# A change to a kernel

A Trainium2 kernel in Tile for eight cores. Each change is traced through the code before it is run; then its result is given, and at the end why.

## The inputs

From the reference program:

~~~python
D_MODEL = 1024
BATCH = 1
SEQ = 2048
DEPTH = 2
EPS = 1e-6
D_LRU = 384
LRU_HEADS = 6
LRU_HEAD_DIM = D_LRU // LRU_HEADS
CONV_WIDTH = 4
LRU_C = 8.0
MLA_HEADS = 6
QK_NOPE_DIM = 64
QK_ROPE_DIM = 32
V_HEAD_DIM = 64
D_MLA = MLA_HEADS * V_HEAD_DIM
Q_LORA_RANK = 384
KV_LORA_RANK = 256
ROPE_BASE = 10000.0
Q_BLOCK = 128
POOL_WINDOWS = (2, 4, 8, 16)
POOL_GROUP_DIM = 64
D_POOL = POOL_GROUP_DIM * len(POOL_WINDOWS)
D_MIX = D_LRU + D_MLA + D_POOL
IN_SIZES = (D_LRU, D_LRU, Q_LORA_RANK, KV_LORA_RANK, QK_ROPE_DIM, D_MLA, D_POOL, D_POOL)
D_IN = sum(IN_SIZES)
kernel_name = "hybrid_lru_mla_pool_trunk"
_drawn_inputs = setup_float32
def setup_float32(seed: int = 0) -> dict:
    key = jax.random.key(0)
    ks = jax.random.split(key, 20)
    def nrm(k, shape, scale):
        return scale * jax.random.normal(k, shape, jnp.float32)
    u = jax.random.uniform(ks[9], (DEPTH, D_LRU), jnp.float32, minval=0.9, maxval=0.999)
    s = u ** (1.0 / LRU_C)
    lru_lambda = jnp.log(s) - jnp.log1p(-s)
    return {
        "x": nrm(ks[0], (BATCH, SEQ, D_MODEL), 1.0),
        "norm_g": 1.0 + nrm(ks[1], (DEPTH, D_MODEL), 0.02),
        "w_in": nrm(ks[2], (DEPTH, D_MODEL, D_IN), D_MODEL ** -0.5),
        "conv_w": nrm(ks[3], (DEPTH, CONV_WIDTH, D_LRU), CONV_WIDTH ** -0.5),
        "conv_b": nrm(ks[4], (DEPTH, D_LRU), 0.01),
        "w_rg": nrm(ks[5], (DEPTH, LRU_HEADS, LRU_HEAD_DIM, LRU_HEAD_DIM), LRU_HEAD_DIM ** -0.5),
        "b_rg": nrm(ks[6], (DEPTH, D_LRU), 0.01),
        "w_ig": nrm(ks[7], (DEPTH, LRU_HEADS, LRU_HEAD_DIM, LRU_HEAD_DIM), LRU_HEAD_DIM ** -0.5),
        "b_ig": nrm(ks[8], (DEPTH, D_LRU), 0.01),
        "lru_lambda": lru_lambda,
        "q_norm_g": 1.0 + nrm(ks[10], (DEPTH, Q_LORA_RANK), 0.02),
        "w_uq": nrm(ks[11], (DEPTH, Q_LORA_RANK, MLA_HEADS * (QK_NOPE_DIM + QK_ROPE_DIM)), Q_LORA_RANK ** -0.5),
        "kv_norm_g": 1.0 + nrm(ks[12], (DEPTH, KV_LORA_RANK), 0.02),
        "w_ukv": nrm(ks[13], (DEPTH, KV_LORA_RANK, MLA_HEADS * (QK_NOPE_DIM + V_HEAD_DIM)), KV_LORA_RANK ** -0.5),
        "w_pool": nrm(ks[14], (DEPTH, len(POOL_WINDOWS), POOL_GROUP_DIM, POOL_GROUP_DIM), POOL_GROUP_DIM ** -0.5),
        "pool_scale": 1.0 + nrm(ks[15], (DEPTH, D_POOL), 0.1),
        "w_out": nrm(ks[16], (DEPTH, D_MIX, D_MODEL), D_MIX ** -0.5),
        "final_norm_g": 1.0 + nrm(ks[17], (D_MODEL,), 0.02),
    }
def setup_float32(seed=0):
    import zlib
    import numpy as np
    out = dict(_drawn_inputs(seed))
    spreads = {}
    factors = {'norm_g': 3.911,
     'b_rg': 8.0,
     'b_ig': 8.0,
     'q_norm_g': 8.0,
     'kv_norm_g': 8.0,
     'final_norm_g': 2.876}
    for name, (base, spread) in spreads.items():
        noise = np.random.default_rng([zlib.crc32(name.encode()), seed]).standard_normal(out[name].shape)
        drawn = base * np.exp(spread * noise) if base else spread * noise
        out[name] = __import__('jax').numpy.asarray(drawn.astype(out[name].dtype))
    for name, factor in factors.items():
        out[name] = (out[name] * factor).astype(out[name].dtype)
    return out
def setup_inputs():
    return {k: jnp.asarray(v).astype(jnp.bfloat16) for k, v in setup_float32(0).items()}
~~~

## The kernel

This version passes the check below.

~~~python
import numpy as np
import concourse.bass as bass
from concourse import mybir
from concourse.replica_groups import get_cc_xor_peer_info
F32 = mybir.dt.float32
BF = mybir.dt.bfloat16
H16 = mybir.dt.float16
R32 = mybir.dt.float32r
ALU = mybir.AluOpType
AF = mybir.ActivationFunctionType
AX = mybir.AxisListType
G8 = [list(range(8))]
EPS = 1e-6
NEG = -1.0e30
SC = 96.0 ** -0.5
def input_shard_spec():
    return {"x": (None, ("core_a", "core_b", "hbm"), None)}
def _tables():
    pos = np.arange(2048, dtype=np.float64)
    inv = 10000.0 ** (-np.arange(0, 32, 2, dtype=np.float64) / 32)
    ang = inv[:, None] * pos[None, :]
    c, s = np.cos(ang), np.sin(ang)
    trig = np.concatenate([c, c, s, s], 0).astype(np.float32)
    rl, r = np.divmod(np.arange(128), 32)
    rk, kap = np.divmod(np.arange(1024), 256)
    d1 = (256 * (rk[None, :] - 3 + rl[:, None]) + kap[None, :] - r[:, None]).astype(np.float32)
    hh, rr = np.divmod(np.arange(64), 32)
    d2 = (128 * hh[None, :] + np.arange(128)[:, None] - rr[None, :]).astype(np.float32)
    thr = np.tile(32.0 * np.arange(8, dtype=np.float32)[None, :], (128, 1))
    ic = np.zeros((128, 2, 2048), np.float32)
    for g, w in enumerate((2, 4, 8, 16)):
        ic[64 * (g % 2):64 * (g % 2) + 64, g // 2, :] = 1.0 / np.minimum(np.arange(1, 2049), w)
    misc = np.concatenate([np.eye(128, dtype=np.float32), thr, d2], 1)
    return trig, d1.astype(np.float16), ic, misc, np.ones((1, 12288), np.float16)
def kernel(tc, ins, outs):
    nc = tc.nc
    out = outs[0]
    trig_d, d1_d, ic_d, misc_d, ones_d = [nc.inline_tensor(t, name="ctab%d" % i) for i, t in enumerate(_tables())]
    pid = nc.partition_id()
    V, A, T, P, SY = nc.vector, nc.scalar, nc.tensor, nc.gpsimd, nc.sync
    with (
        tc.sbuf_pool(name="const", bufs=1) as cp,
        tc.sbuf_pool(name="wts", bufs=1) as wp,
        tc.sbuf_pool(name="act", bufs=1) as ap,
        tc.sbuf_pool(name="dbl", bufs=2) as dp,
        tc.psum_pool(name="ps", bufs=2) as pp,
        tc.manual_schedule(),
    ):
        def psA(shape, dt=F32, name="psA"):
            return pp.tile(shape, dt, name=name, tag="A")
        def psB(shape, dt=F32, name="psB"):
            return pp.tile(shape, dt, name=name, tag="B", bufs=3)
        def psC(shape, dt=F32, name="psC"):
            return pp.tile(shape, dt, name=name, tag="C", bufs=1)
        def load_g(src, nm):
            g = cp.tile([128, 1024], BF, name=nm, tag="gbc")
            A.dma_start(out=g[:], in_=src.broadcast_to([128, 1024]))
            return g
        def w_tiles(l):
            w = {}
            w["r"] = wp.tile([128, 8, 704], R32, name="wr%d" % l, tag="wr")
            w["in"] = wp.tile([128, 8, 1664], BF, name="win%d" % l, tag="win")
            w["ukv"] = wp.tile([128, 2, 2, 6, 64], R32, name="ukv%d" % l, tag="ukv")
            w["uqa"] = wp.tile([128, 3, 6, 128], R32, name="uqa%d" % l, tag="uqa")
            for nm, nt in (("rg", 3), ("ig", 3), ("pl", 2)):
                w[nm] = wp.tile([128, nt, 128], BF, name="%s%d" % (nm, l), tag=nm)
            return w
        def win_src(l):
            return ins["w_in"][l].rearrange("(k p) n -> p k n", p=128)
        def load_win(w, l):
            src = win_src(l)
            SY.dma_start(out=w["in"][:, :, 0:384], in_=src[:, :, 0:384])
            SY.dma_start(out=w["in"][:, :, 1152:1664], in_=src[:, :, 1824:2336])
            SY.dma_start(out=w["in"][:, :, 384:768], in_=src[:, :, 384:768])
            if l == 1:
                load_gb(w, l, SY)
        def load_gb(w, l, e):
            e.dma_start(out=w["in"][:, :, 768:1152], in_=win_src(l)[:, :, 1440:1824])
        def load_bd(w, l):
            for nm, key in (("rg", "w_rg"), ("ig", "w_ig"), ("pl", "w_pool")):
                v = ins[key][l].rearrange("(t two) i j -> two i t j", two=2)
                SY.dma_start(out=w[nm][0:64, :, 0:64], in_=v[0])
                SY.dma_start(out=w[nm][64:128, :, 64:128], in_=v[1])
        def rot_r(w, e):
            e.tensor_scalar(w["r"][:, :, 288:304], w["r"][:, :, 272:288], -1.0, None, op0=ALU.mult)
            e.tensor_copy(w["r"][:, :, 304:320], w["r"][:, :, 256:272])
        def rot_q(w, e):
            u = w["uqa"]
            for k in range(3):
                e.tensor_scalar(u[:, k, :, 96:112], u[:, k, :, 80:96], -1.0, None, op0=ALU.mult)
                e.tensor_copy(u[:, k, :, 112:128], u[:, k, :, 64:80])
        W = w_tiles(0)
        xb = ap.tile([128, 2, 1024], BF, name="xb", tag="PB1")
        stg = cp.tile([128, 12288], BF, name="stg", tag="Kg")
        s_ckv = stg[:, 0:2304].rearrange("p (k n) -> p k n", k=8)
        s_cq = stg[:, 2304:5376].rearrange("p (k n) -> p k n", k=8)
        s_ukv = stg[:, 5376:6912].rearrange("p (k n) -> p k n", k=2)
        s_uq = stg[:, 6912:8640].rearrange("p (k n) -> p k n", k=3)
        misc = cp.tile([128, 200], F32, name="misc")
        trig = cp.tile([128, 256], F32, name="trig")
        pv = ap.tile([128, 384], BF, name="pv", tag="qs")
        src0 = win_src(0)
        warm = ap.tile([128, 512], BF, name="warm", tag="PBx")
        V.memset(warm[:], 0.0)
        V.memset(pv[:], 0.0)
        A.preload_act_table_set("natural_log_exp_and_others")
        SY.dma_start(out=xb[:, 0, :], in_=ins["x"][0, 0:128, :])
        gl = load_g(ins["norm_g"][0:1, :], "g0")
        SY.dma_start(out=xb[:, 1, :], in_=ins["x"][0, 128:256, :])
        A.dma_start(out=misc[:], in_=misc_d[:, :])
        SY.dma_start(out=s_ckv, in_=src0[:, :, 1152:1440])
        SY.dma_start(out=s_cq, in_=src0[:, :, 768:1152])
        SY.dma_start(out=pv[0:8, :], in_=ins["conv_w"].rearrange("l k d -> (l k) d"))
        for j, (nm, n) in enumerate((("conv_b", 384), ("b_rg", 384), ("b_ig", 384), ("lru_lambda", 384), ("q_norm_g", 384), ("kv_norm_g", 256), ("pool_scale", 256))):
            SY.dma_start(out=pv[8 + 2 * j:10 + 2 * j, 0:n], in_=ins[nm][:, :])
        P.dma_start(out=trig[64:128, :], in_=trig_d[:, bass.ds(pid * 256, 256)])
        SY.dma_start(out=s_ukv, in_=ins["w_ukv"][0].rearrange("(k p) n -> p k n", p=128))
        SY.dma_start(out=s_uq, in_=ins["w_uq"][0].rearrange("(k p) n -> p k n", p=128))
        load_win(W, 0)
        for nm in ("rg", "ig", "pl"):
            P.memset(W[nm][:], 0.0)
        load_bd(W, 0)
        d1 = cp.tile([128, 1024], H16, name="d1", tag="mask1")
        SY.dma_start(out=d1[:], in_=d1_d[:, :])
        ic = cp.tile([128, 2, 256], F32, name="ic")
        epsc = cp.tile([128, 1], F32, name="epsc")
        V.memset(epsc[:], EPS)
        lnq = cp.tile([128, 1], F32, name="lnq")
        V.memset(lnq[:], float(np.log(0.25)))
        onesr = cp.tile([128, 128], R32, name="onesr")
        onesf = ap.tile([128, 128], F32, name="onesf", tag="PB0")
        V.memset(onesf[:], 1.0)
        V.tensor_copy(onesr[:], onesf[:])
        ident = cp.tile([128, 128], BF, name="ident")
        identr = cp.tile([128, 128], R32, name="identr")
        ident16 = cp.tile([128, 128], H16, name="ident16")
        V.tensor_copy(identr[:], misc[:, 0:128])
        def warm_up(n):
            for i in range(n):
                wps = psA([128, 512])
                T.matmul(wps[:], warm[:, 0:128], warm[:], start=True, stop=True)
        warm_up(12)
        xres = cp.tile([128, 2, 1024], F32, name="xres")
        Vg = cp.tile([128, 8, 2, 390], H16, name="Vg")
        Vs = cp.tile([128, 2, 6, 65], H16, name="Vs")
        P.memset(Vs[:, :, :, 64:65], 2.0)
        halo = cp.tile([128, 9, 40], F32, name="halo")
        P.memset(halo[:, 0:1, :], 0.0)
        Hc = cp.tile([128, 3, 9], F32, name="Hc")
        P.memset(Hc[:, :, 0:1], 0.0)
        hs = ap.tile([128, 40], F32, name="hs")
        P.memset(hs[:, 39:40], 0.0)
        def rsq(dst, src, n, tmp):
            A.activation(tmp, src, AF.Ln, scale=1.0 / n, bias=epsc[:, 0:1])
            A.activation(dst, tmp, AF.Exp, scale=-0.5)
        def stats(src):
            junk = ap.tile([128, 1024], BF, name="junk", tag="Ks")
            st = dp.tile([128, 4], F32, name="st")
            A.activation(junk[:], src, AF.Square, accum_out=st[:, 0:1])
            rsq(st[:, 2:3], st[:, 0:1], 1024, st[:, 1:2])
            return st
        def scale(src, st, dst_dt, nm):
            o = dp.tile([128, 1024], dst_dt, name=nm, tag="xn")
            V.scalar_tensor_tensor(o[:], src, st[:, 2:3], gl[:], op0=ALU.mult, op1=ALU.mult)
            return o
        def spin_src():
            return W["in"]
        def spin(n):
            wps = psC([128, 512])
            for i in range(n):
                T.matmul(wps[:], ident[:], spin_src()[:, 0, 0:512], start=True, stop=True)
        pvT = cp.tile([128, 3, 32], F32, name="pvT")
        def vec(j, l, t):
            return pvT[:, t, (8 + 2 * j + l):(8 + 2 * j + l) + 1]
        sp4 = cp.tile([128, 3, 2], F32, name="sp4")
        sp8 = cp.tile([128, 3, 2], F32, name="sp8")
        hb = cp.tile([128, 3, 4], F32, name="hb")
        hps = cp.tile([128, 3, 2], F32, name="hps")
        mask1 = d1[:].bitcast(BF)
        mask2 = cp.tile([128, 2, 32], BF, name="mask2")
        def setup_vec():
            q = psC([128, 3, 128], BF)
            for t in range(3):
                T.transpose(q[:, t, :], pv[:, 128 * t:128 * t + 128], ident[:])
            V.tensor_copy(pvT[:], q[:, :, 0:32])
        diag = cp.tile([128, 4, 3, 128], BF, name="diag")
        def build_diag(l, e):
            for k in range(4):
                for t in range(3):
                    e.tensor_scalar(diag[:, k, t, :], ident[:], pvT[:, t, 4 * l + k:4 * l + k + 1], None, op0=ALU.mult)
        def setup_rest():
            lam = pvT[:, :, 14:16]
            nl = cp.tile([128, 3, 2], F32, name="nl")
            rl_ = cp.tile([128, 3, 2], F32, name="rl_")
            V.tensor_scalar(rl_[:], lam, -1.0, 0.0, op0=ALU.mult, op1=ALU.max)
            V.scalar_tensor_tensor(nl[:], rl_[:], 2.0, lam, op0=ALU.mult, op1=ALU.add)
            A.activation(nl[:], nl[:], AF.Exp, scale=-1.0)
            A.activation(nl[:], nl[:], AF.Ln, bias=1.0)
            V.tensor_tensor(rl_[:], rl_[:], nl[:], op=ALU.add)
            V.tensor_scalar(sp4[:], rl_[:], -4.0, None, op0=ALU.mult)
            V.tensor_scalar(sp8[:], rl_[:], -8.0, None, op0=ALU.mult)
            V.tensor_scalar(hb[:], pvT[:, :, 10:14], 0.5, None, op0=ALU.mult)
            V.tensor_scalar(hps[:], pvT[:, :, 20:22], 0.5, None, op0=ALU.mult)
        def setup_masks():
            thr = cp.tile([128, 1], F32, name="thr")
            V.tensor_copy(thr[:], misc[:, 128:136][:, bass.ds(pid, 1)])
            V.tensor_scalar(mask1, d1[:], thr[:, 0:1], NEG, op0=ALU.is_gt, op1=ALU.mult)
            V.tensor_scalar(mask2[:].rearrange("p a b -> p (a b)"), misc[:, 136:200], thr[:, 0:1], NEG, op0=ALU.is_gt, op1=ALU.mult)
        xns = {}
        def out_mm(po_, hf, ks, first, last):
            for i, k in enumerate(ks):
                for n in range(2):
                    T.matmul(po_[:, 512 * n:512 * n + 512], yy[:, k, 128 * hf:128 * hf + 128], wo[:, k, 512 * n:512 * n + 512], start=(first and i == 0), stop=(last and i == len(ks) - 1))
        Kg = None
        for l in range(2):
            win, wr = W["in"], W["r"]
            hT = ap.tile([128, 8, 256], H16, name="hT", tag="hTy")
            hr = ap.tile([128, 8, 256], R32, name="hr", tag="T8")
            def front(hf):
                xn = xns[hf]
                for kk in range(2):
                    q = psB([128, 4, 128], R32)
                    for k in range(4):
                        T.transpose(q[:, k, :], xn[:, 128 * (4 * kk + k):128 * (4 * kk + k + 1)], identr[:])
                    hv = hr[:, 4 * kk:4 * kk + 4, 128 * hf:128 * hf + 128]
                    (V.tensor_copy if kk == 0 else A.copy)(hv, q[:])
                    P.tensor_copy(hT[:, 4 * kk:4 * kk + 4, 128 * hf:128 * hf + 128], hv)
            def proj(ps, off, c0=0, n=256):
                for k in range(8):
                    T.matmul(ps, win[:, k, off:off + 128], hT[:, k, c0:c0 + n], start=(k == 0), stop=(k == 7))
            def projr(dst, off, c0, n):
                for k in range(8):
                    T.matmul(dst, wr[:, k, off:off + 128], hr[:, k, c0:c0 + n], start=(k == 0), stop=(k == 7))
            if l == 0:
                sts = [stats(xb[:, hf, :]) for hf in range(2)]
                xns[0] = scale(xb[:, 0, :], sts[0], R32, "xn")
                xns[1] = scale(xb[:, 1, :], sts[1], R32, "xn")
                front(0)
                front(1)
                A.copy(wr[:, 4:8, 0:288], s_ckv[:, 4:8])
                V.tensor_copy(wr[:, 0:4, 0:288], s_ckv[:, 0:4])
                rot_r(W, V)
                V.tensor_copy(ident[:], misc[:, 0:128])
                V.tensor_copy(ident16[:], misc[:, 0:128])
                A.copy(wr[:, 0:4, 320:704], s_cq[:, 0:4])
                V.tensor_copy(wr[:, 4:8, 320:704], s_cq[:, 4:8])
                P.dma_start(out=ic[:], in_=ic_d[:, :, bass.ds(pid * 256, 256)])
                for k in range(2):
                    for tw in range(2):
                        P.tensor_copy(W["ukv"][:, k, tw], s_ukv[:, k].rearrange("p (h two d) -> p two h d", two=2, d=64)[:, tw])
                for k in range(3):
                    P.tensor_copy(W["uqa"][:, k, :, 0:96], s_uq[:, k].rearrange("p (h d) -> p h d", d=96))
                rot_q(W, P)
                setup_vec()
                build_diag(0, V)
                setup_rest()
            else:
                front(0)
                xns[1] = scale(xres[:, 1, :], sts[1], R32, "xn")
                spin(8)
                pza = psA([128, 3, 256])
                for t in range(3):
                    proj(pza[:, t, 0:128], 128 * t, 0, 128)
                pzc = psC([128, 2, 256])
                for t in range(2):
                    proj(pzc[:, t, 0:128], 1152 + 128 * t, 0, 128)
                front(1)
            pkv = psB([128, 2, 256])
            pkr = psB([128, 256])
            for t in range(2):
                projr(pkv[:, t, :], 128 * t, 0, 256)
            projr(pkr[:], 192, 0, 256)
            if l == 0:
                Kg = cp.tile([97, 8, 6, 256], H16, name="Kg", tag="Kg")
                SY.dma_start(out=Kg[96:97].rearrange("p a b c -> p (a b c)"), in_=ones_d[:, :])
            qr = ap.tile([96, 8, 6, 32], H16, name="qr")
            cg = ap.tile([128, 8, 6], F32, name="cg")
            cm = tc.collective(replica_groups=G8, shared_outs=[halo[:, 1:9, :], Kg[0:96], Vg[:], qr[:]], sems=4, stream="in")
            cc = cm.__enter__()
            sqk = ap.tile([128, 2, 256], R32, name="sqk", tag="PBx")
            A.activation(sqk[:], pkv[:], AF.Square)
            pcq = psA([128, 3, 256])
            projr(pcq[:, 0, :], 320, 0, 256)
            pst = psB([128, 2, 256])
            pss, psq = pst[:, 0, :], pst[:, 1, :]
            for t in range(2):
                T.matmul(pss, onesr[:], sqk[:, t, :], start=(t == 0), stop=(t == 1))
            for t in range(1, 3):
                projr(pcq[:, t, :], 320 + 128 * t, 0, 256)
            KT = ap.tile([128, 5, 256], F32, name="KT", tag="PB0")
            krt, tmpk, skv = KT[:, 0], KT[:, 1], KT[:, 2]
            rsq(skv, pss, 256, tmpk)
            Ks = ap.tile([96, 6, 256], H16, name="Ks", tag="Ks")
            V.tensor_tensor(krt[64:128, :], pkr[64:128, :], trig[64:128, :], op=ALU.mult)
            V.tensor_tensor(Ks[64:96, 0, :], krt[64:96, :], krt[96:128, :], op=ALU.add)
            P.tensor_copy(Ks[64:96, 1:6, :], Ks[64:96, 0:1, :].broadcast_to([32, 5, 256]))
            ckn = ap.tile([128, 2, 256], R32, name="ckn", tag="ckn")
            for t in range(2):
                V.scalar_tensor_tensor(ckn[:, t, :], pkv[:, t, :], vec(5, l, t), skv, op0=ALU.mult, op1=ALU.mult)
            pka = psB([128, 2, 256])
            pkb = psB([128, 256])
            for hp in range(3):
                pk = pka[:, hp, :] if hp < 2 else pkb[:]
                for k in range(2):
                    T.matmul(pk, W["ukv"][:, k, 0, 2 * hp:2 * hp + 2, :].rearrange("p h d -> p (h d)"), ckn[:, k, :], start=(k == 0), stop=(k == 1))
                A.copy(Ks[0:64, 2 * hp, :], pk[0:64, :])
                V.tensor_copy(Ks[0:64, 2 * hp + 1, :], pk[64:128, :])
            i1 = cc.remote_dma_broadcast_einops(Kg[0:96].rearrange("p r h t -> p r (h t)"), Ks[:].rearrange("p h t -> p (h t)"), remote_sem=cc.sems[1], repeat="R p f -> S p R f")
            cc.wait_inc(cc.sems[1], i1, acquire=[Kg[0:96]])
            if l == 0:
                load_gb(W, 0, P)
                setup_masks()
            sqq = ap.tile([128, 3, 256], R32, name="sqq", tag="qs")
            A.activation(sqq[:], pcq[:], AF.Square)
            v3 = lambda a: a.rearrange("p (a b) -> p a b", a=3)
            Z = ap.tile([128, 1700], F32, name="Z", tag="T8")
            hl = v3(Z[:, 0:768])
            zae = Z[:, 768:1158].bitcast(H16).rearrange("p (a b) -> p a b", a=3)
            zce = Z[:, 1158:1700].rearrange("p (a b) -> p a b", a=2)
            c0 = 128 * l
            if l == 0:
                pza = psA([128, 3, 256])
                pzc = psC([128, 2, 256])
            def za_mm(ts):
                for t in ts:
                    proj(pza[:, t, c0:256], 128 * t, c0, 256 - c0)
            def zc_mm():
                for t in range(2):
                    proj(pzc[:, t, c0:256], 1152 + 128 * t, c0, 256 - c0)
            def v_mm():
                for hf in range(2):
                    pvv = psB([128, 6, 64])
                    for k in range(2):
                        T.matmul(pvv[:], ckn[:, k, 128 * hf:128 * hf + 128], W["ukv"][:, k, 1], start=(k == 0), stop=(k == 1))
                    A.copy(Vs[:, hf, :, 0:64], pvv[:])
            def q_lat():
                sq_ = ap.tile([128, 256], F32, name="sq_", tag="PBx")
                rsq(sq_[:], psq, 384, tmpk)
                cqg = ap.tile([128, 3, 256], R32, name="cqg", tag="cqg")
                for t in range(3):
                    V.scalar_tensor_tensor(cqg[:, t, :], pcq[:, t, :], vec(4, l, t), sq_[:], op0=ALU.mult, op1=ALU.mult)
                return cqg
            za_mm((0,) if l == 0 else (0, 1, 2))
            for t in range(3):
                T.matmul(psq, onesr[:], sqq[:, t, :], start=(t == 0), stop=(t == 2))
            cqg = q_lat()
            if l == 0:
                za_mm((1, 2))
                A.copy(zae[:, :, 3:259], pza[:])
            else:
                A.copy(zae[:, :, 3:259], pza[:])
                zc_mm()
                A.copy(zce[:, :, 15:271], pzc[:])
                v_mm()
            pga = psA([128, 768])
            if l == 1:
                proj(pga[:, 0:256], 384)
            qs = ap.tile([96, 8, 6, 32], H16, name="qs", tag="qs")
            qrt = [KT[:, 3:5], ap.tile([128, 2, 256], F32, name="qrt", tag="PBx"), KT[:, 1:3]]
            def rope_add(hp, e):
                e.tensor_tensor(qs[64:96, :, 2 * hp:2 * hp + 2, :].rearrange("p s j r -> p j s r"), qrt[hp][64:96].rearrange("p j (s r) -> p j s r", r=32), qrt[hp][96:128].rearrange("p j (s r) -> p j s r", r=32), op=ALU.add)
            for hp in range(3):
                pq = psB([128, 2, 256])
                for j in range(2):
                    for k in range(3):
                        T.matmul(pq[:, j, :], W["uqa"][:, k, 2 * hp + j, :], cqg[:, k, :], start=(k == 0), stop=(k == 2))
                for j in range(2):
                    A.copy(qs[0:64, :, 2 * hp + j, :], pq[0:64, j, :].rearrange("p (s r) -> p s r", r=32))
                V.tensor_tensor(qrt[hp][64:128], pq[64:128], trig[64:128, :].unsqueeze(1).broadcast_to([64, 2, 256]), op=ALU.mult)
                if hp == 1:
                    rope_add(0, V)
            rope_add(1, V)
            rope_add(2, V)
            if l == 0:
                zc_mm()
                A.copy(zce[:, :, 15:271], pzc[:])
                v_mm()
            P.tensor_copy(hs[:, 0:9].rearrange("p (a b) -> p a b", b=3), zae[:, :, 256:259])
            P.tensor_copy(hs[:, 9:39].rearrange("p (a b) -> p a b", b=15), zce[:, :, 256:271])
            i1 = cc.remote_dma_broadcast_einops(halo[:, 1:9, :], hs[:], remote_sem=cc.sems[0], repeat="R p f -> S p R f")
            cc.wait_inc(cc.sems[0], i1, acquire=[halo[:, 1:9, :]])
            i1 = cc.remote_dma_broadcast_einops(qr[:].rearrange("p r h t -> p r (h t)"), qs[:].rearrange("p s h t -> p s (h t)"), remote_sem=cc.sems[3], rearrange="R p S f -> S p R f")
            cc.wait_inc(cc.sems[3], i1, acquire=[qr[:]])
            i2 = cc.remote_dma_broadcast_einops(Vg[:].rearrange("p r a f -> p r (a f)"), Vs[:].rearrange("p a h d -> p (a h d)"), remote_sem=cc.sems[2], repeat="R p f -> S p R f")
            cc.wait_inc(cc.sems[2], i2, acquire=[Vg[:]])
            if l == 0:
                for hf in range(2):
                    P.tensor_copy(xres[:, hf, :], xb[:, hf, :])
                Wn = w_tiles(1)
                src1 = win_src(1)
                P.dma_start(out=Wn["r"][:, :, 0:288], in_=src1[:, :, 1152:1440])
                P.dma_start(out=Wn["r"][:, :, 320:704], in_=src1[:, :, 768:1152])
                us = ins["w_ukv"][1].rearrange("(k p) (h two d) -> p k two h d", p=128, two=2, d=64)
                for k in range(2):
                    for tw in range(2):
                        P.dma_start(out=Wn["ukv"][:, k, tw], in_=us[:, k, tw])
                us = ins["w_uq"][1].rearrange("(k p) (h d) -> p k h d", p=128, d=96)
                for k in range(3):
                    P.dma_start(out=Wn["uqa"][:, k, :, 0:96], in_=us[:, k])
            for t in range(l, 3):
                proj(pga[:, 256 * t:256 * t + 256], 384 + 128 * t)
            LA = ap.tile([128, 1536], F32, name="LA", tag="PB0")
            LB = ap.tile([128, 1536], F32, name="LB", tag="PB1")
            thr_, thi = v3(LA[:, 0:768]), v3(LA[:, 768:1536])
            al, a2 = v3(LB[:, 0:768]), v3(LB[:, 768:1536])
            P.tensor_copy(zce[:, :, 0:15], halo[:, bass.ds(pid, 1), 9:39].rearrange("p o (a b) -> p (o a) b", b=15))
            SP0 = ap.tile([128, 1152], F32, name="SP0", tag="P0")
            SP1 = ap.tile([128, 1152], F32, name="SP1", tag="P1")
            s2 = SP0[:, 0:540].rearrange("p (a b) -> p a b", a=2)
            s4 = SP0[:, 540:1076].rearrange("p (a b) -> p a b", a=2)
            pm = SP1[:, 0:512].rearrange("p (a b) -> p a b", a=2)
            s8, s16 = SP1[:, 512:776], SP1[:, 776:1032]
            P.tensor_tensor(s2, zce[:, :, 1:271], zce[:, :, 0:270], op=ALU.add)
            P.tensor_tensor(s4, s2[:, :, 2:270], s2[:, :, 0:268], op=ALU.add)
            P.tensor_tensor(s8, s4[:, 1, 4:268], s4[:, 1, 0:264], op=ALU.add)
            P.tensor_tensor(s16[64:128, :], s8[64:128, 8:264], s8[64:128, 0:256], op=ALU.add)
            P.tensor_tensor(pm[0:64, 0, :], s2[0:64, 0, 14:270], ic[0:64, 0, :], op=ALU.mult)
            P.tensor_tensor(pm[64:128, 0, :], s4[64:128, 0, 12:268], ic[64:128, 0, :], op=ALU.mult)
            P.tensor_tensor(pm[0:64, 1, :], s8[0:64, 8:264], ic[0:64, 1, :], op=ALU.mult)
            P.tensor_tensor(pm[64:128, 1, :], s16[64:128, :], ic[64:128, 1, :], op=ALU.mult)
            pb = ap.tile([128, 2, 256], H16, name="pb", tag="ckn")
            P.tensor_tensor(pb[:], pm, zce[:, :, 15:271], op=ALU.subtract)
            def gate_mm(off, nt, ps):
                pg = ps([128, nt * 256])
                for t in range(nt):
                    proj(pg[:, 256 * t:256 * t + 256], off + 128 * t)
                return pg
            def gate_tanh(pg, nt):
                th = dp.tile([128, 768], H16, name="thg", tag="xn")
                A.activation(th[:, 0:nt * 256], pg[:], AF.Tanh, scale=0.5)
                return th
            def gate_mul(pg, th, sg):
                n = pg.shape[-1]
                V.scalar_tensor_tensor(sg.rearrange("p a b -> p (a b)"), th[:, 0:n], 1.0, pg[:], op0=ALU.add, op1=ALU.mult)
            sga = ap.tile([128, 3, 256], H16, name="sga")
            sgb = ap.tile([128, 3, 256], H16, name="sgb")
            sgc = ap.tile([128, 2, 256], H16, name="sgc")
            A.preload_act_table_set("exp_and_others")
            tga = gate_tanh(pga, 3)
            gate_mul(pga, tga, sga[:])
            pgc = gate_mm(1408, 2, psC)
            tgc = gate_tanh(pgc, 2)
            V.tensor_copy(zae[:, :, 0:3], halo[:, bass.ds(pid, 1), 0:9].rearrange("p o (a b) -> p (o a) b", b=3))
            gate_mul(pgc, tgc, sgc[:])
            xa = ap.tile([128, 3, 256], H16, name="xa")
            sth = ap.tile([128, 3], F32, name="sth")
            def gate_b():
                pgb = gate_mm(768, 3, psA)
                tgb = gate_tanh(pgb, 3)
                gate_mul(pgb, tgb, sgb[:])
            def conv():
                pcv = [psB([128, 2, 256]), psB([128, 256])]
                for t in range(3):
                    pc = pcv[0][:, t, :] if t < 2 else pcv[1][:]
                    for k in range(4):
                        T.matmul(pc, diag[:, k, t, :], zae[:, t, k:k + 256], start=(k == 0), stop=(k == 3))
                    A.activation(xa[:, t, :], pc, AF.Identity, bias=vec(0, l, t))
            def ri():
                for t in range(3):
                    pri = psB([128, 2, 256])
                    for i_, nm in enumerate(("rg", "ig")):
                        T.matmul(pri[:, i_, :], W[nm][:, t, :], xa[:, t, :], start=True, stop=True)
                    A.activation(thr_[:, t, :], pri[:, 0, :], AF.Tanh, scale=0.5, bias=hb[:, t, l:l + 1], accum_out=sth[:, t:t + 1])
                    A.activation(thi[:, t, :], pri[:, 1, :], AF.Tanh, scale=0.5, bias=hb[:, t, 2 + l:3 + l])
            cs = ap.tile([128, 6], F32, name="cs")
            q2 = ap.tile([97, 6, 256], H16, name="q2", tag="cqg")
            V.tensor_copy(q2[0:96].rearrange("p h (a b) -> p h a b", b=32), qr[:, ::-1].rearrange("p a h b -> p h a b"))
            if l == 0:
                load_win(Wn, 1)
                wo = wp.tile([128, 8, 1024], BF, name="wo0", tag="wo")
                SY.dma_start(out=wo[:], in_=ins["w_out"][0].rearrange("(k p) n -> p k n", p=128))
            yy = ap.tile([128, 8, 256], H16, name="y", tag="hTy")
            def lru_in():
                V.scalar_tensor_tensor(thi, thi, 1.0, a2, op0=ALU.add, op1=ALU.mult)
            def lru_body():
                for t in range(3):
                    V.tensor_tensor_scan(hl[:, t, :], al[:, t, :], thi[:, t, :], 0.0, op0=ALU.mult, op1=ALU.add)
                V.tensor_copy(cs[:, 3:6], hl[:, :, 255])
            def lru_tail():
                for t in range(3):
                    V.tensor_tensor_scan(Hc[:, t, 1:9], cg[:, :, t], cg[:, :, 3 + t], 0.0, op0=ALU.mult, op1=ALU.add)
                hin = ap.tile([128, 3], F32, name="hin")
                V.tensor_copy(hin[:].unsqueeze(2), Hc[:, :, bass.ds(pid, 1)])
                for t in range(3):
                    V.tensor_tensor_scan(hl[:, t, :], al[:, t, :], thi[:, t, :], hin[:, t:t + 1], op0=ALU.mult, op1=ALU.add)
                P.tensor_tensor(yy[:, 0:3, :], hl, sga[:], op=ALU.mult)
            def pool_tail():
                ppl = psB([128, 2, 256])
                for t in range(2):
                    T.matmul(ppl[:, t, :], W["pl"][:, t, :], pb[:, t, :], start=True, stop=True)
                for t in range(2):
                    V.scalar_tensor_tensor(yy[:, 6 + t, :], ppl[:, t, :], hps[:, t, l:l + 1], sgc[:, t, :], op0=ALU.mult, op1=ALU.mult)
            mx = ap.tile([128, 6, 2], H16, name="mx")
            m3 = ap.tile([128, 6, 4], F32, name="m3")
            def s1(h, c):
                s = psA([128, 1024])
                c0 = 128 if c == 0 else 0
                r0 = 4 if c == 2 else 0
                for b in range(2):
                    T.matmul(s[:, 512 * b:512 * b + 512], q2[0:96, h, c0:c0 + 128], Kg[0:96, r0 + 2 * b:r0 + 2 * b + 2, h, :], start=True, stop=True)
                if c == 1:
                    V.tensor_reduce(m3[:, h, 1:2], s[:], axis=AX.X, op=ALU.max)
                else:
                    jk = ap.tile([128, 1024], BF, name="jk", tag="Ks")
                    V.tensor_tensor_reduce(jk[:], s[:], mask1, op0=ALU.add, op1=ALU.max, scale=1.0, scalar=NEG, accum_out=m3[:, h, c:c + 1])
                if c == 0:
                    V.tensor_copy(mx[:, h, 1:2], m3[:, h, 0:1])
                if c == 2:
                    V.tensor_tensor(mx[:, h, 0:1], m3[:, h, 1:2], m3[:, h, 2:3], op=ALU.max)
            def mt(h):
                pm_ = psB([128, 256])
                for hf in range(2):
                    T.matmul(pm_[96:97, 128 * hf:128 * hf + 128], mx[:, h, hf:hf + 1], ident[:], start=True, stop=True)
                A.activation(q2[96:97, h, :], pm_[96:97, :], AF.Copy, scale=-1.0)
            banks = ((0,), (1, 7), (2, 6), (3, 5), (4,))
            offs, o_ = {}, 0
            for bk in banks:
                for r in bk:
                    offs[r] = o_
                    o_ += 2 * (256 - 32 * r)
            def s2_(h, k):
                s = psB([128, 512])
                base = offs[banks[k][0]]
                end = base
                for i, r in enumerate(banks[k]):
                    w_ = 256 - 32 * r
                    v = s[:, offs[r] - base:offs[r] - base + 2 * w_].rearrange("p (a b) -> p a b", a=2)
                    for hh in range(2):
                        T.matmul(v[:, hh, :], Kg[:, r, h, 128 * hh:128 * hh + 128], q2[:, h, 0:w_], start=(hh == 0), stop=False)
                    T.matmul(v[:, :, w_ - 32:w_], ident[:], mask2[:], start=False, stop=True)
                    end += 2 * w_
                A.activation(Pb[h % 2][:, base:end], s[:, 0:end - base], AF.Exp, scale=SC)
            def pv_(h, po, hf):
                nr = 8 if hf == 0 else 4
                order = [0] + list(range(2, 2 * nr)) + [1]
                for b in order:
                    r, hh = b // 2, b % 2
                    w_ = 256 - 32 * r
                    c0 = offs[r] + hh * w_ + 128 * hf
                    m = min(128, w_ - 128 * hf)
                    T.matmul(po[0:m, hf, h % 2, :], Pb[h % 2][:, c0:c0 + m], Vg[:, r, hh, 65 * h:65 * h + 65], start=(b == 0), stop=(b == 1))
            def fin_pair(hp, po):
                rl = dp.tile([128, 2, 2, 1], F32, name="rl")
                V.reciprocal(rl[:], po[:, :, :, 64:65])
                on = dp.tile([128, 2, 2, 64], H16, name="on")
                V.tensor_tensor(on[:], po[:, :, :, 0:64], rl[:].broadcast_to([128, 2, 2, 64]), op=ALU.mult)
                return on
            def send_pair(hp, on):
                pt = psB([128, 8, 32], H16)
                for hf in range(2):
                    T.transpose(pt[:, 4 * hf:4 * hf + 4, :].rearrange("p a b -> p (a b)"), on[:, hf].rearrange("p a b -> p (a b)"), ident16[:])
                A.copy(osb[:, hp, ::-1], pt[:])
                i1 = cc.remote_dma_broadcast_einops(orc[:, hp], osb[:, hp], remote_sem=cc.sems[hp], rearrange="R p S f -> S p R f")
                cc.wait_inc(cc.sems[hp], i1, acquire=[orc[:, hp]])
            def recv_pair(hp):
                V.tensor_tensor(yy[:, 3 + hp, :], orc[:, hp].rearrange("p s r -> p (s r)"), sgb[:, hp, :], op=ALU.mult)
            conv()
            s1(0, 0)
            ri()
            s1(0, 1)
            gate_b()
            for t in range(3):
                A.activation(a2[:, t, :], thr_[:, t, :], AF.Exp, scale=sp8[:, t, l:l + 1], bias=sp8[:, t, l:l + 1])
            V.tensor_scalar(a2, a2, 1.0, -1e-18, op0=ALU.subtract, op1=ALU.min)
            V.tensor_scalar(sth[:], sth[:], 256.0, None, op0=ALU.add)
            V.tensor_tensor(sth[:], sth[:], sp4[:, :, l], op=ALU.mult)
            A.preload_act_table_set("natural_log_exp_and_others")
            A.activation(a2, a2, AF.Ln, scale=-1.0)
            A.activation(a2, a2, AF.Exp, scale=0.5, bias=lnq[:, 0:1])
            P.tensor_tensor(a2, a2, xa[:], op=ALU.mult)
            for t in range(3):
                A.activation(al[:, t, :], thr_[:, t, :], AF.Exp, scale=sp4[:, t, l:l + 1], bias=sp4[:, t, l:l + 1])
            A.activation(cs[:, 0:3], sth[:], AF.Exp)
            spin(3)
            s1(0, 2)
            spin(3)
            s1(1, 0)
            spin(3)
            mt(0)
            s1(1, 1)
            spin(3)
            s1(1, 2)
            Pb = [ap.tile([128, 2304], H16, name="Pb%d" % i, tag="P%d" % i) for i in range(2)]
            gl = load_g(ins["norm_g"][1:2, :] if l == 0 else ins["final_norm_g"][:].unsqueeze(0), "g%d" % (l + 1))
            def load_next():
                for nm in ("rg", "ig", "pl"):
                    P.memset(Wn[nm][:], 0.0)
                load_bd(Wn, 1)
                rot_r(Wn, P)
                rot_q(Wn, P)
                build_diag(1, P)
            po = None
            ons = {}
            stream = [(h, c) for h in range(2, 6) for c in range(3)]
            slots = ((0, 1, 3), (0, 1, 3), (0, 2), (0, 2), (0, 1), ())
            for h in range(6):
                if h >= 1 and h % 2 == 1:
                    po = psC([128, 2, 2, 65])
                for k in range(5):
                    s2_(h, k)
                    if k == 2 and h >= 1:
                        pv_(h - 1, po, 0)
                    if k in slots[h]:
                        s1(*stream.pop(0))
                    if k == 2 and h % 2 == 1 and h >= 3:
                        send_pair((h - 3) // 2, ons[(h - 3) // 2])
                    if k == 3 and h == 1:
                        pool_tail()
                        osb = ap.tile([128, 3, 8, 32], H16, name="osb", tag="ckn")
                    if (k == 3 and h < 3) or (k == 4 and h in (3, 4)):
                        mt(h + 1)
                if h >= 1:
                    pv_(h - 1, po, 1)
                    if h % 2 == 0:
                        ons[(h - 1) // 2] = fin_pair((h - 1) // 2, po)
                if h == 1:
                    cm.__exit__(None, None, None)
                    orc = ap.tile([128, 3, 8, 32], H16, name="orc")
                    souts = [orc[:], cg[:]]
                    if l == 1:
                        fin = [wp.tile([128, 8, 1024], BF, name="fin%d" % i, tag=("win", "wr")[i]) for i in range(2)]
                        souts += [fin[0][:], fin[1][:]]
                    cm = tc.collective(replica_groups=G8, shared_outs=souts, sems=4 + 5 * l, stream="out")
                    cc = cm.__enter__()
                    if l == 0:
                        load_next()
                    lru_in()
                if h == 2:
                    lru_body()
                    i1 = cc.remote_dma_broadcast_einops(cg[:], cs[:], remote_sem=cc.sems[3], repeat="R p f -> S p R f")
                    cc.wait_inc(cc.sems[3], i1, acquire=[cg[:]])
                if h == 4:
                    lru_tail()
            for hf in range(2):
                pv_(5, po, hf)
            on2 = fin_pair(2, po)
            for hp in range(2):
                recv_pair(hp)
            pos = [psA([128, 1024]), None]
            out_mm(pos[0], 0, (6, 7, 3, 0, 1, 2), True, False)
            send_pair(2, on2)
            out_mm(pos[0], 0, (4,), False, False)
            pos[1] = psA([128, 1024])
            out_mm(pos[1], 1, (0, 1, 2, 6), True, False)
            recv_pair(2)
            xsrc = [xres[:, hf, :] for hf in range(2)]
            out_mm(pos[0], 0, (5,), False, True)
            V.tensor_tensor(xres[:, 0, :], pos[0][:], xsrc[0], op=ALU.add)
            sts = [stats(xres[:, 0, :]), None]
            out_mm(pos[1], 1, (7, 3, 4, 5), False, True)
            if l == 0:
                V.tensor_tensor(xres[:, 1, :], pos[1][:], xsrc[1], op=ALU.add)
                sts[1] = stats(xres[:, 1, :])
                W = Wn
                xns[0] = scale(xres[:, 0, :], sts[0], R32, "xn")
                spin(12)
                cm.__exit__(None, None, None)
                wo = wp.tile([128, 8, 1024], BF, name="wo1", tag="wo")
                SY.dma_start(out=wo[:], in_=ins["w_out"][1].rearrange("(k p) n -> p k n", p=128))
        ov = out[0].rearrange("(r a p) d -> a p r d", a=2, p=128)
        for hf in range(2):
            if hf == 1:
                V.tensor_tensor(xres[:, 1, :], pos[1][:], xsrc[1], op=ALU.add)
                sts[1] = stats(xres[:, 1, :])
            fo = dp.tile([128, 1024], BF, name="fo", tag="xn")
            pieces = ((0, 256), (256, 512), (512, 1024)) if hf == 0 else ((0, 512), (512, 1024))
            for n, (a, b) in enumerate(pieces):
                sem = cc.sems[4 + 3 * hf + n]
                fv = fin[hf][:].rearrange("p a b -> p (a b)")[:, 8 * a:8 * b].rearrange("p (r c) -> p r c", r=8)
                V.scalar_tensor_tensor(fo[:, a:b], xres[:, hf, a:b], sts[hf][:, 2:3], gl[:, a:b], op0=ALU.mult, op1=ALU.mult)
                for arm in tc.SwitchCoreId([mybir.EngineType.Pool, mybir.EngineType.SP], n=128):
                    rank = arm.logical % 8
                    if rank == 0:
                        SY.dma_start(out=ov[hf, :, 0, a:b], in_=fo[:, a:b])
                        cc.wait_inc(sem, 80, acquire=[fv])
                        SY.dma_start(out=ov[hf, :, 1:8, a:b], in_=fv[:, 1:8, :])
                    else:
                        peer = get_cc_xor_peer_info(arm.logical, rank)
                        cc.remote_dma(fv[:, rank, :], fo[:, a:b], remote_sem=sem, pid=peer.peer_pid, routing_id=peer.peer_routing_id, dma_engine_mask=peer.peer_dma_mask)
        cm.__exit__(None, None, None)
~~~

## The check

Each version is built for the chip and then run in the instruction-level simulator with its race detector on. The run must end, and the outputs must be finite and agree with the reference within bounds. A version can fail by a data race, a semaphore race, a deadlock, NaN or inf, wrong values, a read of memory that it has not written, or a refusal by the build. The simulator fills memory that was never written with NaN and refuses most reads of bytes that still belong to an earlier tile. Tile gives a tile its slot at its first write; tiles of one tag take their slots in the order in which the code first writes them, while other ready work may be reordered; a deadlock over slots is found when the kernel is built.

## Change 1, to the kernel above

~~~diff
--- before.py
+++ after.py
@@ -224,7 +224,7 @@
                         T.transpose(q[:, k, :], xn[:, 128 * (4 * kk + k):128 * (4 * kk + k + 1)], identr[:])
                     hv = hr[:, 4 * kk:4 * kk + 4, 128 * hf:128 * hf + 128]
                     (V.tensor_copy if kk == 0 else A.copy)(hv, q[:])
-                    P.tensor_copy(hT[:, 4 * kk:4 * kk + 4, 128 * hf:128 * hf + 128], hv)
+                    (P.tensor_copy if kk == 0 or l == 0 else A.copy)(hT[:, 4 * kk:4 * kk + 4, 128 * hf:128 * hf + 128], hv)
             def proj(ps, off, c0=0, n=256):
                 for k in range(8):
                     T.matmul(ps, win[:, k, off:off + 128], hT[:, k, c0:c0 + n], start=(k == 0), stop=(k == 7))
@@ -237,6 +237,7 @@
                 xns[1] = scale(xb[:, 1, :], sts[1], R32, "xn")
                 front(0)
                 front(1)
+                warm_up(6)
                 A.copy(wr[:, 4:8, 0:288], s_ckv[:, 4:8])
                 V.tensor_copy(wr[:, 0:4, 0:288], s_ckv[:, 0:4])
                 rot_r(W, V)
@@ -251,26 +252,26 @@
                 for k in range(3):
                     P.tensor_copy(W["uqa"][:, k, :, 0:96], s_uq[:, k].rearrange("p (h d) -> p h d", d=96))
                 rot_q(W, P)
-                setup_vec()
-                build_diag(0, V)
-                setup_rest()
             else:
                 front(0)
                 xns[1] = scale(xres[:, 1, :], sts[1], R32, "xn")
-                spin(8)
+                spin(4)
                 pza = psA([128, 3, 256])
                 for t in range(3):
                     proj(pza[:, t, 0:128], 128 * t, 0, 128)
+                front(1)
                 pzc = psC([128, 2, 256])
                 for t in range(2):
                     proj(pzc[:, t, 0:128], 1152 + 128 * t, 0, 128)
-                front(1)
             pkv = psB([128, 2, 256])
             pkr = psB([128, 256])
             for t in range(2):
                 projr(pkv[:, t, :], 128 * t, 0, 256)
             projr(pkr[:], 192, 0, 256)
             if l == 0:
+                setup_vec()
+                build_diag(0, V)
+                setup_rest()
                 Kg = cp.tile([97, 8, 6, 256], H16, name="Kg", tag="Kg")
                 SY.dma_start(out=Kg[96:97].rearrange("p a b c -> p (a b c)"), in_=ones_d[:, :])
             qr = ap.tile([96, 8, 6, 32], H16, name="qr")
@@ -280,12 +281,11 @@
             sqk = ap.tile([128, 2, 256], R32, name="sqk", tag="PBx")
             A.activation(sqk[:], pkv[:], AF.Square)
             pcq = psA([128, 3, 256])
-            projr(pcq[:, 0, :], 320, 0, 256)
             pst = psB([128, 2, 256])
             pss, psq = pst[:, 0, :], pst[:, 1, :]
             for t in range(2):
                 T.matmul(pss, onesr[:], sqk[:, t, :], start=(t == 0), stop=(t == 1))
-            for t in range(1, 3):
+            for t in range(2):
                 projr(pcq[:, t, :], 320 + 128 * t, 0, 256)
             KT = ap.tile([128, 5, 256], F32, name="KT", tag="PB0")
             krt, tmpk, skv = KT[:, 0], KT[:, 1], KT[:, 2]
@@ -303,8 +303,11 @@
                 pk = pka[:, hp, :] if hp < 2 else pkb[:]
                 for k in range(2):
                     T.matmul(pk, W["ukv"][:, k, 0, 2 * hp:2 * hp + 2, :].rearrange("p h d -> p (h d)"), ckn[:, k, :], start=(k == 0), stop=(k == 1))
+            for hp in range(3):
+                pk = pka[:, hp, :] if hp < 2 else pkb[:]
                 A.copy(Ks[0:64, 2 * hp, :], pk[0:64, :])
                 V.tensor_copy(Ks[0:64, 2 * hp + 1, :], pk[64:128, :])
+            projr(pcq[:, 2, :], 320 + 256, 0, 256)
             i1 = cc.remote_dma_broadcast_einops(Kg[0:96].rearrange("p r h t -> p r (h t)"), Ks[:].rearrange("p h t -> p (h t)"), remote_sem=cc.sems[1], repeat="R p f -> S p R f")
             cc.wait_inc(cc.sems[1], i1, acquire=[Kg[0:96]])
             if l == 0:
@@ -454,6 +457,8 @@
                     pc = pcv[0][:, t, :] if t < 2 else pcv[1][:]
                     for k in range(4):
                         T.matmul(pc, diag[:, k, t, :], zae[:, t, k:k + 256], start=(k == 0), stop=(k == 3))
+                for t in range(3):
+                    pc = pcv[0][:, t, :] if t < 2 else pcv[1][:]
                     A.activation(xa[:, t, :], pc, AF.Identity, bias=vec(0, l, t))
             def ri():
                 for t in range(3):
@@ -513,32 +518,37 @@
                     T.matmul(pm_[96:97, 128 * hf:128 * hf + 128], mx[:, h, hf:hf + 1], ident[:], start=True, stop=True)
                 A.activation(q2[96:97, h, :], pm_[96:97, :], AF.Copy, scale=-1.0)
             banks = ((0,), (1, 7), (2, 6), (3, 5), (4,))
-            offs, o_ = {}, 0
+            offs, po_, pw, o_ = {}, {}, {}, 0
             for bk in banks:
+                oo = 0
                 for r in bk:
-                    offs[r] = o_
-                    o_ += 2 * (256 - 32 * r)
+                    offs[r] = oo
+                    oo += 2 * (256 - 32 * r)
+            for r in range(8):
+                pw[r] = {2: 194, 3: 194, 6: 66, 7: 66}.get(r, 256 - 32 * r)
+                po_[r] = o_
+                o_ += 2 * pw[r]
+            def pview(h, r):
+                return Pb[h % 2][:, po_[r]:po_[r] + 2 * pw[r]].rearrange("p (a b) -> p a b", a=2)
             def s2_(h, k):
                 s = psB([128, 512])
-                base = offs[banks[k][0]]
-                end = base
-                for i, r in enumerate(banks[k]):
+                vs = []
+                for r in banks[k]:
                     w_ = 256 - 32 * r
-                    v = s[:, offs[r] - base:offs[r] - base + 2 * w_].rearrange("p (a b) -> p a b", a=2)
+                    v = s[:, offs[r]:offs[r] + 2 * w_].rearrange("p (a b) -> p a b", a=2)
+                    vs.append(v)
                     for hh in range(2):
                         T.matmul(v[:, hh, :], Kg[:, r, h, 128 * hh:128 * hh + 128], q2[:, h, 0:w_], start=(hh == 0), stop=False)
                     T.matmul(v[:, :, w_ - 32:w_], ident[:], mask2[:], start=False, stop=True)
-                    end += 2 * w_
-                A.activation(Pb[h % 2][:, base:end], s[:, 0:end - base], AF.Exp, scale=SC)
+                for r, v in zip(banks[k], vs):
+                    A.activation(pview(h, r)[:, :, 0:256 - 32 * r], v, AF.Exp, scale=SC)
             def pv_(h, po, hf):
                 nr = 8 if hf == 0 else 4
                 order = [0] + list(range(2, 2 * nr)) + [1]
                 for b in order:
                     r, hh = b // 2, b % 2
-                    w_ = 256 - 32 * r
-                    c0 = offs[r] + hh * w_ + 128 * hf
-                    m = min(128, w_ - 128 * hf)
-                    T.matmul(po[0:m, hf, h % 2, :], Pb[h % 2][:, c0:c0 + m], Vg[:, r, hh, 65 * h:65 * h + 65], start=(b == 0), stop=(b == 1))
+                    m = min(128, pw[r] - 128 * hf)
+                    T.matmul(po[0:m, hf, h % 2, :], pview(h, r)[:, hh, 128 * hf:128 * hf + m], Vg[:, r, hh, 65 * h:65 * h + 65], start=(b == 0), stop=(b == 1))
             def fin_pair(hp, po):
                 rl = dp.tile([128, 2, 2, 1], F32, name="rl")
                 V.reciprocal(rl[:], po[:, :, :, 64:65])
@@ -580,7 +590,10 @@
             s1(1, 1)
             spin(3)
             s1(1, 2)
-            Pb = [ap.tile([128, 2304], H16, name="Pb%d" % i, tag="P%d" % i) for i in range(2)]
+            Pb = [ap.tile([128, 2448], H16, name="Pb%d" % i, tag="P%d" % i) for i in range(2)]
+            for i in range(2):
+                for r in (2, 3, 6, 7):
+                    P.memset(pview(i, r)[:, :, 256 - 32 * r:pw[r]], 0.0)
             gl = load_g(ins["norm_g"][1:2, :] if l == 0 else ins["final_norm_g"][:].unsqueeze(0), "g%d" % (l + 1))
             def load_next():
                 for nm in ("rg", "ig", "pl"):
@@ -641,19 +654,19 @@
             send_pair(2, on2)
             out_mm(pos[0], 0, (4,), False, False)
             pos[1] = psA([128, 1024])
-            out_mm(pos[1], 1, (0, 1, 2, 6), True, False)
+            out_mm(pos[1], 1, (0, 1, 2), True, False)
             recv_pair(2)
             xsrc = [xres[:, hf, :] for hf in range(2)]
             out_mm(pos[0], 0, (5,), False, True)
             V.tensor_tensor(xres[:, 0, :], pos[0][:], xsrc[0], op=ALU.add)
             sts = [stats(xres[:, 0, :]), None]
-            out_mm(pos[1], 1, (7, 3, 4, 5), False, True)
+            out_mm(pos[1], 1, (6, 7, 3, 4, 5), False, True)
             if l == 0:
                 V.tensor_tensor(xres[:, 1, :], pos[1][:], xsrc[1], op=ALU.add)
                 sts[1] = stats(xres[:, 1, :])
                 W = Wn
                 xns[0] = scale(xres[:, 0, :], sts[0], R32, "xn")
-                spin(12)
+                spin(9)
                 cm.__exit__(None, None, None)
                 wo = wp.tile([128, 8, 1024], BF, name="wo1", tag="wo")
                 SY.dma_start(out=wo[:], in_=ins["w_out"][1].rearrange("(k p) n -> p k n", p=128))
~~~

### Trace

1. The hunks in order.
   - `front`: for l=1, kk=1 the `hT` copy moves from P to A.
   - `warm_up(6)` is added after `front` in layer 0 (tag A, `warm` on PBx).
   - `setup_vec`, `build_diag` and `setup_rest` move after `projr(pkr...)`; they touch psC, `pvT` and `diag`.
   - Layer 1: `spin(4)`, and `front(1)` moves between `pza` and `pzc`.
   - `pcq`: t=0 moves after the `pss` matmuls, t=2 moves after the `Ks` copies.
   - K matmuls are all issued before their copies.
   - `conv`: matmuls are issued before activations.
   - `offs`, `po_`, `pw` and `pview`: new `Pb` layout, one Exp per r, m taken from `pw`, `Pb` at 2448 elements, pads zeroed by P.
   - `out_mm` on `pos[1]`: k=6 moves; `spin(9)`.

2. `front`. `A.copy(hT[...], hv)` reads SBUF `hr`, just written by `A.copy(hv, q[:])` for kk=1. The write-then-read on one engine is a tracked tile dependency. Both operands are SBUF and the cast is to fp16, which ScalarE may do. `hT` quarters are disjoint.

3. `warm_up(6)`. Each `wps` is one bank of tag A with no reader. `warm` was memset at the top, and PBx is next taken by `sqk`, written later. Layer 0's `pcq` and `pza` follow in turn. This closes.

4. Moved setup. Who reads `pvT` first now? `vec(5, l, t)` in the `ckn` loop, after the new place. `diag` is first read in `conv`, and `sp4`, `sp8`, `hb`, `hps` later still. `ident` is written by V before the transposes. `pv` lives on tag "qs"; its next holder, `sqq`, is first written after the K broadcast, past the transposes. psC has one buffer: `q` is read by `V.tensor_copy(pvT[:]...)`, and the next psC tile in layer 0 is `pzc`, later. No later T result feeds V's part of the setup, so no cycle forms. `Kg` takes the `stg` slot after every `stg` reader, as its position is unchanged relative to those.

5. Layer 1 order. `front(1)` needs `xns[1]`, scaled beforehand, and two psB tiles, each drained by V or A. `pza` and `pzc` use only `hT` columns 0:128, from `front(0)`; columns 128:256 are read by `za_mm((0,1,2))` with c0=128, after `front(1)`. The psC slot passes from `spin` to `pzc`, with no reader holding it. This closes.

6. `pcq`. It spans two banks: t=0 and 1 in the first, t=2 in the second. Weight columns for t=2 are 576:704, the end of `wr`. The first reader, `A.activation(sqq[:], pcq[:], AF.Square)`, is after all three. `hr` shares T8 with `Z`, whose first write, `A.copy(zae...)`, is later than the t=2 projection. `pst` still holds `pss` and later `psq`; `skv` reads the former before the group that starts in `psq`.

7. K matmuls. hp=0 and hp=1 share bank `pka`. Does hp=1's `start` damage hp=0's finished result, now not yet read? The Trainium skill's PSUM page says `first_mm` clears bits and leaves data, and hp=0's group has ended. The same argument closes `conv`, where t=0 and t=1 share `pcv[0]`. Slots: `pkv`, `pkr`, `pst`, then `pka` on `pkr`'s slot after `krt`, and `pkb` on `pkv`'s after `ckn`; no copy is needed to free a slot for the next matmul.

8. Score layout. `offs` is now bank-local: r=1→0, r=7→448 (448+64=512); r=2→0, r=6→384 (+128=512); r=3→0, r=5→320 (+192=512). Each fits `[128,512]`. The first r's group is stopped before the second's `start`. The Exps come after both groups, with views `[128,2,w]` equal in shape on both sides.

9. `Pb` layout. `pw` = 256, 224, 194, 194, 128, 96, 66, 66, sum 1224; twice that is 2448, the new width. `po_` runs 0, 512, 960, 1348, 1736, 1992, 2184, 2316, ending at 2448. `po_` as `out_mm`'s parameter only shadows it, and `pview` looks up `Pb` at call time, after its assignment.

10. Are padded columns read before being written? `pv_` hf=1: r=2 and r=3 read 128:194; hf=0: r=6 and r=7 read 0:66. Exp writes up to 192, 160, 64 and 32. The memset covers 192:194, 160:194, 64:66 and 32:66, for both hh and both buffers. Other r: hf=0 takes 128,128,128,128,128,96 for r=0..5, and hf=1 takes 128 and 96 for r=0,1, all real columns. The memset precedes the first `s2_`, and layer 1 makes new tiles and repeats it. Later heads on `Pb[h % 2]` rewrite only real columns, so zeros persist. fp16 SBUF is legal for GpSimd.

11. Slot handover. P's memset is now the first write of tags P0 and P1; `SP0` and `SP1` are last read by P for `pb`, earlier on the same queue, and Tile's release covers cross-core order. No deadlock appears.

12. Accumulation at m=66. The output reaches quadrants 0 to 2. Bits there are set by b=0, which is m=128 with `start`, so all later matmuls add. Rows 64–65 or the rest receive 0 × finite `Vg`; b=1 closes the group with m=128 or 96. Values are unchanged.

13. Space: P0 and P1 grow from 4608 to 4896 bytes, 576 in all. With 32-byte rounding: const 61,792; wts 82,944 (22,528+26,624+6,144+9,216+2,048+16,384); act 58,496; dbl 2×4,672=9,344. The total is 212,576 against 208 KiB = 212,992. It fits by 416 bytes, assuming no further reserve.

14. `pos[1]`: k runs 0,1,2, then 6,7,3,4,5: eight, start on 0, stop on 5. `yy[:,5]` is written by `recv_pair(2)` before. The spins only write scratch.

15. No fault was found. The riskiest new access is `pv_`'s read of pad columns, closed by `P.memset(pview(i, r)[:, :, 256 - 32 * r:pw[r]], 0.0)`. The tight SBUF total is the remaining doubt. The forecast is a pass.

Verdict before the run: it passes the check (chance of passing: 87 in 100).

### Result

The version passed the check.

## Why change 1 passed

A near version was refused by the build:

~~~text
ValueError: Not enough space for pool "dbl" with 9.125 kb per partition, max_allocated=0 in MemoryType.SB. There was 8.4375 kb per partition left
Pool allocated at kernel.py:45
~~~

From that version to this one:

~~~diff
--- before.py
+++ after.py
@@ -526,5 +526,5 @@
                     oo += 2 * (256 - 32 * r)
             for r in range(8):
-                pw[r] = {2: 224, 3: 224, 6: 96, 7: 96}.get(r, 256 - 32 * r)
+                pw[r] = {2: 194, 3: 194, 6: 66, 7: 66}.get(r, 256 - 32 * r)
                 po_[r] = o_
                 o_ += 2 * pw[r]
@@ -591,5 +591,5 @@
             spin(3)
             s1(1, 2)
-            Pb = [ap.tile([128, 2688], H16, name="Pb%d" % i, tag="P%d" % i) for i in range(2)]
+            Pb = [ap.tile([128, 2448], H16, name="Pb%d" % i, tag="P%d" % i) for i in range(2)]
             for i in range(2):
                 for r in (2, 3, 6, 7):
~~~

The easiest place to break was SBUF space, since padding lengthens both `Pb` tiles. With `{2: 224, 3: 224, 6: 96, 7: 96}` the near version's eight widths sum to 1344, giving `Pb` 2688 elements, or 5376 bytes each. Its build failed: "dbl" needed 9.125 kb and 8.4375 kb (8640 bytes) was left.

Here, with `pw[r] = {2: 194, 3: 194, 6: 66, 7: 66}`, the eight widths sum to 1224 and `Pb` is 2448 elements, 4896 bytes. Two tiles save 960 bytes, so 9600 bytes are left for 9344: 256 spare. The rule that a pool must fit in what is left comes from the message. The kernel before the change, with 4608 bytes per tile, had 832 spare.

The narrower pad is still covered. `pv_` reads columns up to `pw[r]`, Exp writes only `256 - 32 * r`, and `P.memset(pview(i, r)[:, :, 256 - 32 * r:pw[r]], 0.0)` fills the difference for both buffers, so the extra rows add zero. A run without that memset: not run.

On a chip. No chip run of this version is shown, and a pass in the simulator leaves that open.

The trace in hindsight. The forecast was right. Steps 10 and 13 decided it: pads are zeroed, and the space fits.

Step 13's "It fits by 416 bytes" is wrong. Its sums of printed tiles recount to 212,576, but the message implies 9600 bytes left for "dbl", not 9760, so the margin is 256. The assumption "no further reserve", a guess, misses 160 bytes whose owner is not printed.

Step 12's "b=1 closes the group with m=128 or 96" is wrong: b=1 gives r=0, so m=min(128, 256-128)=128 for hf=1 and 128 for hf=0.

Step 4 names `vec(5, l, t)` as the first reader of `pvT`; `build_diag(0, V)` reads it earlier, after its write in `setup_vec`.

Step 11's "first write of tags P0 and P1" holds only for the `Pb` tiles: `SP0` and `SP1` are written on those tags earlier in each layer, and of the two only `SP1` (as `pm`) is read for `pb`. The handover still closes, since P does all of those reads before the memset.

The result settles the space doubt.

To carry over. When a change pads tiles in a nearly full SBUF, total every pool in bytes with the padded widths and treat a margin of a few hundred bytes as uncertain; then match each padded read to the line that fills it.
